# A change to a kernel

A Trainium2 kernel in raw Bass. Each change is traced through the code before it is run; then its result is given, and at the end why.

## The inputs

From the reference program:

~~~python
D_MODEL = 1024
BATCH = 1
SEQ = 512
DEPTH = 2
DEC_BATCH = 8
DEC_SEQ = 1
PAST_LEN = 4096
PAGE_SIZE = 128
N_EVEN = (DEPTH + 1) // 2
N_ODD = DEPTH // 2
CHUNK = 64
CONV_W = 4
EPS = 1e-6
DN_HEADS = 4
DN_DK = 128
DN_DV = 128
DN_QK = DN_HEADS * DN_DK
DN_V = DN_HEADS * DN_DV
DN_CONV_DIM = 2 * DN_QK + DN_V
SSM_HEADS = 8
SSM_P = 64
SSM_INNER = SSM_HEADS * SSM_P
SSM_GROUPS = 2
SSM_N = 128
SSM_CONV_DIM = SSM_INNER + 2 * SSM_GROUPS * SSM_N
MIX_EVEN = DN_V + SSM_INNER
IN_EVEN = DN_CONV_DIM + 2 * DN_HEADS + DN_V + SSM_INNER + SSM_CONV_DIM + SSM_HEADS
GLA_HEADS = 4
GLA_DK = 128
GLA_DV = 256
GLA_K = GLA_HEADS * GLA_DK
GLA_V = GLA_HEADS * GLA_DV
GLA_LR = 16
GLA_NORMALIZER = 16.0
IN_ODD = 2 * GLA_K + 2 * GLA_V + GLA_LR
PEER_HEADS = 8
PEER_DQ = 256
PEER_NKEYS = 128
PEER_TOPK = 16
PEER_N = PEER_NKEYS * PEER_NKEYS
PEER_BLOCK = 256
kernel_name = "hybrid_gdn_ssd_gla_peer_step"
~~~

The reference program's inputs, by name, type and shape:

~~~text
x_prompt: float32 [1, 512, 1024]
x_sample: float32 [8, 1, 1024]
state_dn_conv: float32 [1, 8, 3, 1536]
state_dn: float32 [1, 8, 4, 128, 128]
state_ssm_conv: float32 [1, 8, 3, 1024]
state_ssm: float32 [1, 8, 8, 64, 128]
state_gla: float32 [1, 8, 4, 128, 256]
ln_mix: float32 [2, 1024]
ln_ffn: float32 [2, 1024]
ln_final: float32 [1024]
w_in_even: float32 [1, 1024, 3600]
w_out_even: float32 [1, 1024, 1024]
dn_conv_w: float32 [1, 4, 1536]
dn_a_log: float32 [1, 4]
dn_dt_bias: float32 [1, 4]
dn_norm_w: float32 [1, 128]
ssm_conv_w: float32 [1, 4, 1024]
ssm_conv_b: float32 [1, 1024]
ssm_a_log: float32 [1, 8]
ssm_dt_bias: float32 [1, 8]
ssm_d: float32 [1, 8]
ssm_norm_w: float32 [1, 512]
w_in_odd: float32 [1, 1024, 3088]
gla_w_gate2: float32 [1, 16, 512]
gla_b_gate: float32 [1, 512]
gla_norm_w: float32 [1, 256]
w_out_odd: float32 [1, 1024, 1024]
peer_w_q: float32 [2, 1024, 2048]
peer_keys1: float32 [2, 8, 128, 128]
peer_keys2: float32 [2, 8, 128, 128]
peer_u: float32 [2, 16384, 1024]
peer_v: float32 [2, 16384, 1024]
~~~

## The kernel

This version passes the check below. Parts that the changes do not touch are left out, as marked.

~~~python
import concourse.bass as bass
from concourse import mybir
from contextlib import ExitStack
P = 128
D = 1024
KD = D // P
NP_TOK = 512
NS_TOK = 8
T = 520
EPS = 1e-6
NKEY = 128
TOPK = 16
PH = 8
NEXP = NKEY * NKEY
NPICK = PH * TOPK
RING = 7
SMALL = 8
DIAGS = 4
WSLOTS = 3
STEPS = 138
LEVELS = 7
GC = 32
BIG = 1e30
IDENT, ONES, CAUSAL, STRICT, LEVEL0 = 0, 1, 2, 3, 4
GLAMASK = LEVEL0 + LEVELS
NMASK = GLAMASK + 1
NLOADS = 11
GEMMS = [("even_in", 28), ("even_out", 8), ("query0", 16), ("odd_in", 24), ("odd_out", 8), ("query1", 16)]
BLOCKS = dict(GEMMS)
BASE = {name: sum(b for _, b in GEMMS[:k]) for k, (name, _) in enumerate(GEMMS)}
NBLOCKS = sum(BLOCKS.values())
S = 4
PAIR_AT = (0, 256)
PAIR_N = (256, 264)
MAXN = 264
TILE_AT = (0, 128, 256, 384, 512)
ROWS = (P, P, P, P, NS_TOK)
ORDER = [(name, p) for names in (("even_in", "even_out", "query0"), ("odd_in", "odd_out", "query1"))
         for p in range(2) for name in names]
FIRST_BLOCK = {k: sum(BLOCKS[n] for n, _ in ORDER[:i]) for i, k in enumerate(ORDER)}
UNITS = [(L, t) for L in range(2) for t in (0, 1, S, 2, 3)]
COUNT = [NS_TOK if t == S else NPICK for _, t in UNITS]
FIRST = [sum(COUNT[:u]) for u in range(len(UNITS) + 1)]
HSLOT = (0, 1, 0, 1, 2)
BEFORE = {u: [v for v in range(u) if HSLOT[UNITS[v][1]] == HSLOT[UNITS[u][1]]][-1:] for u in range(len(UNITS))}
END = 1 << 30
EVEN_B, ODD_A, ODD_B = 0, 260, 521
RATE = 6
TOPK_AT = [(-1, 1, -1), (0, 5, 127), (209, 6, 255), (237, 6, 263), (264, 5, 391),
           (423, 3, 519), (521, 5, 647), (723, 6, 775), (751, 6, 783), (785, 3, 911)]
def even_slot(p, off):
    return min(EVEN_B + off, FIRST[2] - 1) if p else -1
def odd_slot(p, off):
    return min(ODD_B + off, FIRST[7] - 1) if p else min(ODD_A + off, FIRST[5] - 1)
def topk_slot(u, off):
    at, _, limit = TOPK_AT[u]
    return -1 if u == 0 else min(at + off, limit)
def step_off(u, i):
    return 5 + i // TOPK_AT[u][1]
def done_off(j):
    return (KD * j + KD - 1) // RATE
E_NORM, E_IN, E_GATE, E_L2, E_SCAN, E_SCAN_LEN = 0, 8, 46, 52, 56, 37
E_SAMPLE, E_MIX, E_OUT, E_QUERY = 130, 162, 169, 186
O_NORM, O_IN, O_GK, O_SCAN, O_SCAN_LEN = 0, 13, 46, 54, 18
O_SAMPLE = 90
O_MIX, O_OUT, O_QUERY = (91, 130), (99, 138), (116, 155)
class Strand:
    def __init__(self, work):
        self.work = work
        self.slot = next(work, END)
    def upto(self, now):
        while self.slot <= now:
            self.slot = next(self.work, END)
def build_program(nc, io):
    f32, u32 = mybir.dt.float32, mybir.dt.uint32
    ALU = mybir.AluOpType
    ACT = mybir.ActivationFunctionType
    X = mybir.AxisListType.X
    with ExitStack() as ctx:
        def sb(name, shape, dt=f32):
            return ctx.enter_context(nc.sbuf_tensor(name, shape, dt))
        sems = {}
        def sem(name):
            if name not in sems:
                sems[name] = ctx.enter_context(nc.semaphore(name))
            return sems[name]
# ... lines 87 to 90 left out
        iota = sb("iota", [P, TOPK])
        oneh = sb("oneh", [P, NS_TOK * NS_TOK])
        eps = sb("eps", [P, 4])
        conv_w = sb("conv_w", [P, 20, 4])
# ... lines 95 to 101 left out
        ps = ctx.enter_context(nc.psum_tensor("ps", [P, 8, 512], f32))
        ident = masks[:, IDENT, :]
        ones = masks[:, ONES, :]
        causal = masks[:, CAUSAL, :]
        def mask4(k):
            return masks[:, k:k + 1, :].to_broadcast([P, 4, P])
        def bank4(bank):
            return ps[:, bank, :].rearrange("p (h i) -> p h i", h=4)
        ring = sb("ring", [P, RING, 2 * D])
        htok = sb("htok", [P, 3, D])
        otok = sb("otok", [P, D])
        diag = sb("diag", [P, DIAGS, P])
        picked = sb("picked", [P, 2, NPICK], u32)
        gates = sb("gates", [P, 2, NPICK])
        ids = sb("ids", [P, 2, NPICK])
        tail_gate = sb("tail_gate", [P, NS_TOK])
        tail_pick = sb("tail_pick", [P, NS_TOK], u32)
        pre = sb("pre", [P, SMALL])
        act_v = sb("act_v", [P, SMALL])
        gated = sb("gated", [P, SMALL])
        hT = sb("hT", [P, KD, MAXN])
        state = sb("state", [P, 1024])
# ... lines 124 to 126 left out
        KEEP = 8912
        keep = sb("keep", [P, KEEP])
        SCRATCH = 11400
        scratch = sb("scratch", [P, SCRATCH])
        class Region:
            def __init__(self, of, size, at=0):
                self.of, self.at, self.end = of, at, size
            def take(self, *shape, dt=f32):
# ... lines 135 to 140 left out
                if dt != f32:
                    v = v.bitcast(dt)
                if len(shape) == 2:
                    v = v.rearrange("p (a b) -> p a b", a=shape[0])
                if len(shape) == 3:
# ... lines 146 to 227 left out
        FINAL = ((0, 256, 7, 792), (256, 128, 9, 916), (384, 136, 10, END - 1))
        def norm_no(k, p):
            return 8 + p if k == 4 else 4 * (k // 2) + 2 * p + k % 2
        def norm_cols(k, p):
            return FINAL[p][0:2] if k == 4 else (PAIR_AT[p], PAIR_N[p])
        def norm_slot(k, p):
            if k == 4:
                return lambda off: FINAL[p][3] + off if p < 2 else END - 1
            if k < 2:
                base = E_NORM if k == 0 else E_OUT
                return lambda off: even_slot(p, base + off)
            base = O_NORM if k == 2 else O_OUT[p]
            return lambda off: odd_slot(p, base + off)
        def square_off(k, c):
            return c if k % 2 == 0 else done_off(c) + 1
        def even_scan(n):
            return lambda off: even_slot(n // 2, E_SCAN + E_SCAN_LEN * (n % 2) + off)
        def odd_scan(n):
            return lambda off: odd_slot(n // 2, O_SCAN + O_SCAN_LEN * (n % 2) + off)
        block = ctx.enter_context(nc.Block())
        @block.sync
        def _(sp):
            n = 0
            for dst, src in ((masks[:, :, :], io["masks"]), (xT[:, :, :], io["xT"]), (ln[:, :, :], io["ln"]),
# ... lines 252 to 255 left out
                             (a_log[:, :], io["a_log"].to_broadcast([P, 12]))):
                sp.dma_start(dst, src).then_inc(sem("params"), 16)
                n += 1
            assert n == NLOADS
# ... lines 260 to 267 left out
        def _(pool):
            LAG = RING
            def even(p):
                def at(off):
                    return even_slot(p, off + LAG)
# ... lines 273 to 280 left out
                for n in (2 * p, 2 * p + 1):
                    slot = even_scan(n)
                    for l in range(1, LEVELS):
                        yield -1 if not p else slot(8 + 2 * (l - 1) + LAG)
                        pool.wait_ge(sem("n_ready"), n + 1)
                        if 6 * n + l > 4:
# ... lines 287 to 309 left out
                def at(off):
                    return odd_slot(p, off + LAG)
# ... lines 312 to 330 left out
                yield at(O_QUERY[p])
                pool.wait_ge(sem("h_ready"), norm_no(3, p) + 1)
                pool.dma_start(keys, io["keys"][1]).then_inc(sem("keys_loaded"), 16)
            def mixers():
                for layer in (even, odd):
                    for p in range(2):
                        yield from layer(p)
                for p in range(3):
                    yield norm_slot(4, p)(20 + LAG)
                    pool.wait_ge(sem("h_ready"), norm_no(4, p) + 1)
                    c0, n = norm_cols(4, p)
                    pool.dma_start(io["o_y"][:, :, c0:c0 + n], y_out[p]).then_inc(sem("y_stored"), 16)
            pool.iota(iota[:, :], pattern=[[1, TOPK]], base=0, channel_multiplier=0,
                      allow_small_or_imprecise_dtypes=True).then_inc(sem("iota_ready"), 1)
            front = Strand(mixers())
            front.upto(-1)
            for u, (L, t) in enumerate(UNITS):
                if t == S:
                    pool.wait_ge(sem("tail_chosen"), L + 1)
                else:
                    pool.wait_ge(sem("chosen"), u + 1)
                for k in range(COUNT[u]):
                    g = FIRST[u] + k
                    index = tail_pick[:, k:k + 1] if t == S else picked[:, HSLOT[t], k:k + 1]
                    if g >= RING:
                        pool.wait_ge(sem("v_done"), g - RING + 1)
                    pool.indirect_dma_start(
                        out=ring[:, g % RING, :], out_offset=None, in_=io["uv"][L],
                        in_offset=bass.IndirectOffsetOnAxis(ap=index, axis=0)).then_inc(sem(f"uv_loaded{g % RING}"), 16)
                    front.upto(g)
            front.upto(END - 1)
            pool.wait_ge(sem("conv_stored"), 32)
            pool.wait_ge(sem("even_stored"), 64)
            pool.wait_ge(sem("gla_stored"), 16)
            pool.wait_ge(sem("gla_chunk_stored0"), 32)
            pool.wait_ge(sem("gla_chunk_stored1"), 32)
            pool.wait_ge(sem("y_stored"), 48)
        @block.tensor
        def _(pe):
            def mm(out, lhsT, rhs, start=True, stop=True):
                return pe.matmul(out, lhsT, rhs, start=start, stop=stop)
            def norm(k, p):
                n = norm_cols(k, p)[1]
                yield norm_slot(k, p)(square_off(k, KD - 1) + 1)
                pe.wait_ge(sem("squares_added"), (norm_no(k, p) + 1) * KD)
                mm(ps[:, 2, 0:n], ones, nacc[:, 0:n]).then_inc(sem("ssq_ready"), 1)
            def gemm(name, p, slot, off, norm):
                n = PAIR_N[p]
                yield slot(p, off)
                pe.wait_ge(sem("h_ready") if norm is not None else sem("mix_ready"),
                           norm_no(norm, p) + 1 if norm is not None else 2 * (name == "odd_out") + p + 1)
                for j in range(BLOCKS[name]):
                    b = FIRST_BLOCK[name, p] + j
# ... lines 384 to 392 left out
            def scan_even(n):
                slot = even_scan(n)
                at = 128 * (n % 2)
                def col(b):
                    return conv[:, b, at:at + P]
# ... lines 398 to 408 left out
                for h in range(4):
                    last = mm(ps[:, 6, h * P:(h + 1) * P], beta[:, n, h:h + 1].to_broadcast([P, P]), ident)
                last.then_inc(sem("rows_ready"), 1)
                yield slot(6)
# ... lines 413 to 422 left out
                for h in range(4):
                    last = pe.transpose(ps[:, 3, h * P:(h + 1) * P], col(4 + h), ident)
                last.then_inc(sem("kk_ready"), 1)
                yield slot(9)
                pe.wait_ge(sem("p0_ready"), n + 1)
                for h in range(4):
                    last = pe.transpose(ps[:, 7, h * P:(h + 1) * P], pmat[:, h, :], ident)
                last.then_inc(sem("x0_ready"), 1)
                yield slot(10)
                for h in range(4):
                    last = pe.transpose(ps[:, 4, h * P:(h + 1) * P], col(8 + h), ident)
                last.then_inc(sem("kk_ready"), 1)
                for l in range(1, LEVELS):
# ... lines 436 to 448 left out
                    if l == 2:
                        for j in range(2):
                            mm(ps[:, 5, j * P:(j + 1) * P], col(16 + j), col(18 + j))
                        for j in range(2):
                            pe.transpose(ps[:, 5, 256 + j * P:256 + (j + 1) * P], col(16 + j), ident)
                    if l == 3:
                        for b in range(4):
                            last = pe.transpose(ps[:, 6, b * P:(b + 1) * P], col(12 + b), ident)
                        last.then_inc(sem("ssm_mm"), 1)
                    if l < LEVELS - 1:
# ... lines 459 to 495 left out
            ROW_BANK = (2, 3, 6, 7)
            def sample_even():
                def slot(off):
                    return even_slot(1, E_SAMPLE + off)
# ... lines 500 to 632 left out
                def slot(off):
                    return odd_slot(1, O_SAMPLE + off)
# ... lines 635 to 659 left out
            def odd(p):
# ... lines 661 to 689 left out
                last.then_inc(sem("sums_ready"), 1)
                yield from gemm("odd_out", p, odd_slot, O_OUT[p], None)
                yield from norm(3, p)
                yield from gemm("query1", p, odd_slot, O_QUERY[p], 3)
            def mixers():
                pe.wait_ge(sem("params"), 16 * NLOADS)
                for layer in (even, odd):
                    for p in range(2):
                        yield from layer(p)
                for p in range(3):
                    yield from norm(4, p)
            def choice():
                for u, (L, t) in enumerate(UNITS):
                    rows, p = ROWS[t], t >= 2
                    at = TILE_AT[t] - PAIR_AT[p]
# ... lines 705 to 710 left out
                    if t == 3:
                        pe.wait_ge(sem("dotted"), FIRST[u - 1])
                    for k in range(2 * PH):
                        if k % 4 == 0:
# ... lines 715 to 719 left out
                    for c in range(KD):
                        last = pe.transpose(ps[0:rows, 4 + c // 4, (c % 4) * P:(c % 4 + 1) * P], hT[:, c, at:at + rows], ident)
                    last.then_inc(sem("htok_mm"), 1)
                    if t == S:
# ... lines 724 to 726 left out
                        for side in range(2):
                            last = pe.transpose(ps[:, 7, side * NS_TOK:(side + 1) * NS_TOK], ids[0:NS_TOK, side, :],
                                                ident[0:NS_TOK, 0:NS_TOK])
                        last.then_inc(sem("tail_mm"), 1)
            def spread(L, b):
                if b >= 2:
                    pe.wait_ge(sem("dotted"), FIRST[5 * L + 2] + b - 1)
                for h in range(2):
                    last = mm(ps[:, 4 + 2 * (b % 2) + h, :], ident[0:NS_TOK, b:b + 1].to_broadcast([NS_TOK, P]),
                              htok[0:NS_TOK, 2, 512 * h:512 * h + 512])
                last.then_inc(sem("spread"), 1)
            front, choose = Strand(mixers()), Strand(choice())
            front.upto(-1)
            choose.upto(-1)
            for u, (L, t) in enumerate(UNITS):
                if t == S:
                    pe.wait_ge(sem("tail_chosen"), L + 1)
                    pe.wait_ge(sem("htok_ready"), u + 2)
                    spread(L, 0)
                    spread(L, 1)
                if u:
                    pe.wait_ge(sem("added"), u)
                for k in range(COUNT[u]):
                    g = FIRST[u] + k
                    pe.wait_ge(sem("weighed"), g + 1)
                    for h in range(2):
                        if t == S:
                            out, weight = ps[0:NS_TOK, h, :], diag[:, g % DIAGS, 0:NS_TOK]
                        else:
                            out, weight = ps[:, h, :], diag[:, g % DIAGS, :]
                        last = mm(out, weight, ring[:, g % RING, D + 512 * h:D + 512 * h + 512], k == 0, k == COUNT[u] - 1)
                    last.then_inc(sem("v_done"), 1)
                    if t == S and k + 2 < NS_TOK:
                        spread(L, k + 2)
                    front.upto(g)
                    choose.upto(g)
                pe.wait_ge(sem("otok_ready"), u + 1)
                rows = ROWS[t]
                for c in range(KD):
                    out = ps[:, 0, c * rows:(c + 1) * rows] if t == S else ps[:, c // 4, (c % 4) * P:(c % 4 + 1) * P]
                    last = pe.transpose(out, otok[0:rows, c * P:(c + 1) * P], ident[0:rows, 0:rows])
                last.then_inc(sem("out_mm"), 1)
            front.upto(END - 1)
        @block.scalar
        def _(act):
            def f(out, in_, func, **k):
                return act.activation(out, in_, func, **k)
            def square(k, p, c):
                c0, n = norm_cols(k, p)
                q = norm_no(k, p)
                if k == 4:
                    act.wait_ge(sem("added"), FINAL[p][2])
                elif k % 2:
                    act.wait_ge(sem("gemm_free"), FIRST_BLOCK[("even_out", "odd_out")[k // 2], p] + c + 1)
                elif k:
                    act.wait_ge(sem("added"), (2, 5)[p])
                if q * KD + c > 1:
                    act.wait_ge(sem("squares_added"), q * KD + c - 1)
                f(nsq[:, c % 2, 0:n], xT[:, c, c0:c0 + n], ACT.Square).then_inc(sem("squares_ready"), 1)
            def root(k, p):
                n = norm_cols(k, p)[1]
                act.wait_ge(sem("ssq_ready"), norm_no(k, p) + 1)
                f(nrt[:, 0:n], ps[:, 2, 0:n], ACT.Sqrt, scale=1.0 / D, bias=eps[:, 0:1]).then_inc(sem("root_ready"), 1)
            def norm(k, p):
                slot = norm_slot(k, p)
                for c in range(KD):
                    yield slot(square_off(k, c))
                    square(k, p, c)
                yield slot(square_off(k, KD - 1) + 2)
                root(k, p)
            def copy(name, p, j, dst):
                b = FIRST_BLOCK[name, p] + j
                act.wait_ge(sem("gemm_done"), b + 1)
                f(dst, ps[:, 2 + b % 2, 0:PAIR_N[p]], ACT.Copy).then_inc(sem("gemm_free"), 1)
            def query_copies(L, p, slot, off):
                for j in range(2 * PH):
                    yield slot(p, off + done_off(j) + 1)
                    if p and j == 0:
                        for name, count in ((("even_stored", 64),), (("gla_chunk_stored0", 32), ("gla_chunk_stored1", 32)))[L]:
                            act.wait_ge(sem(name), count)
                    copy(f"query{L}", p, j, query[:, j, 0:PAIR_N[p]])
            def roots(count, out, in_, scale, e):
                act.wait_ge(sem("sums_ready"), count)
                f(out, in_, ACT.Sqrt, scale=scale, bias=eps[:, e:e + 1]).then_inc(sem("roots_ready"), 1)
            def scan_even(n):
                slot = even_scan(n)
# ... lines 813 to 817 left out
                for l in range(1, LEVELS):
                    yield slot(12 + 3 * (l - 1))
                    act.wait_ge(sem("vt_mm"), 6 * n + l)
                    f(vt, bank4(2), ACT.Copy).then_inc(sem("vt_ready"), 1)
                yield slot(29)
                act.wait_ge(sem("wt_mm"), n + 1)
                f(wt, bank4(7), ACT.Copy, scale=-1.0).then_inc(sem("wt_ready"), 1)
                yield slot(30)
                act.wait_ge(sem("vn_mm"), n + 1)
                f(vn, bank4(2), ACT.Copy).then_inc(sem("vn_ready"), 1)
            def even(p):
                n = PAIR_N[p]
                yield from norm(0, p)
                for j in range(28):
# ... lines 832 to 836 left out
                    else:
                        copy("even_in", p, j, gz[:, j - 20, 0:n])
                    if j % 4 == 1 and 4 < j < 24:
                        i = j // 4 - 1
                        act.wait_ge(sem("conv_done"), 20 * p + 4 * i + 4)
# ... lines 842 to 862 left out
                act.wait_ge(sem("gates_abs"), p + 1)
                f(g_abs[:, r], g_abs[:, r], ACT.Exp, scale=-1.0).then_inc(sem("gates_exp"), 1)
                if p == 0:
                    f(neg_a, a_log[:, :], ACT.Exp)
# ... lines 867 to 888 left out
            def scan_odd(n):
                slot = odd_scan(n)
                yield slot(1)
                act.wait_ge(sem("dm_ready"), n + 1)
                f(e_q, dm, ACT.Exp)
                f(e_k, dm, ACT.Exp, scale=-1.0)
                f(e_b, bt, ACT.Exp)
                f(dl, dl, ACT.Exp).then_inc(sem("exps_ready"), 1)
                yield slot(3)
                act.wait_ge(sem("v_mm"), n + 1)
                f(vtok, ps[:, 3:5, :].rearrange("p b (v i) -> p (b v) i", v=4), ACT.Copy).then_inc(sem("vtok_ready"), 1)
            def odd(p):
                n = PAIR_N[p]
# ... lines 902 to 907 left out
                act.wait_ge(sem("glr_ones"), p + 1)
                f(glrT[0:16, 0:n], ps[0:16, 4, 0:n], ACT.Copy).then_inc(sem("glr_ready"), 1)
                yield odd_slot(p, O_GK + 4)
                act.wait_ge(sem("gk_abs"), p + 1)
                f(gk2, gk2, ACT.Exp, scale=-1.0).then_inc(sem("act_gk"), 1)
                if p:
                    f(sm_a2, sm_a2, ACT.Exp, scale=-1.0).then_inc(sem("act_gk"), 1)
                act.wait_ge(sem("act_gk"), (1, 4)[p])
                f(gk2, gk2, ACT.Ln, bias=eps[:, 2:3]).then_inc(sem("act_gk"), 1)
                if p:
                    f(sm_a2, sm_a2, ACT.Ln, bias=eps[:, 2:3]).then_inc(sem("act_gk"), 1)
                    yield odd_slot(p, O_GK + 5)
                    act.wait_ge(sem("sm_gk"), 1)
                    f(sm_a, sm_a, ACT.Exp, scale=1.0 / 16).then_inc(sem("sm_alpha"), 1)
                for i in range(2):
                    yield from scan_odd(2 * p + i)
# ... lines 924 to 937 left out
            def mixers():
                act.wait_ge(sem("params"), 16 * NLOADS)
                act.wait_ge(sem("eps_ready"), 1)
                for layer in (even, odd):
                    for p in range(2):
                        yield from layer(p)
                for p in range(3):
                    yield from norm(4, p)
            def choice():
                for u, (L, t) in enumerate(UNITS):
                    rows = ROWS[t]
                    yield topk_slot(u, 4)
                    act.wait_ge(sem("score_mm"), u + 1)
                    if u:
                        act.wait_ge(sem("chosen"), u)
                    f(score[0:rows].rearrange("p (b k) i -> p b (k i)", b=4), ps[0:rows, 4:8, :], ACT.Copy)\
                        .then_inc(sem("score_ready"), 1)
                    yield topk_slot(u, 6)
                    act.wait_ge(sem("htok_mm"), u + 1)
                    for v in BEFORE[u]:
                        act.wait_ge(sem("dotted"), FIRST[v + 1])
                    f(htok[0:rows, HSLOT[t], :].rearrange("p (b i) -> p b i", b=2), ps[0:rows, 4:6, :], ACT.Copy)\
                        .then_inc(sem("htok_ready"), 1)
                    yield topk_slot(u, step_off(u, 122))
                    act.wait_ge(sem("best_diff"), u + 1)
                    f(diff[0:rows], diff[0:rows], ACT.Exp).then_inc(sem("best_exp"), 1)
            front, choose = Strand(mixers()), Strand(choice())
            front.upto(-1)
            choose.upto(-1)
            for u, (L, t) in enumerate(UNITS):
                for k in range(COUNT[u]):
                    g = FIRST[u] + k
                    s = g % SMALL
                    act.wait_ge(sem("dotted"), g + 1)
                    f(act_v[:, s:s + 1], pre[:, s:s + 1], ACT.Gelu_apprx_tanh).then_inc(sem("gelu_done"), 1)
                    act.wait_ge(sem("gelu_done"), g + 1)
                    gate = tail_gate[:, k:k + 1] if t == S else gates[:, HSLOT[t], k:k + 1]
                    f(gated[:, s:s + 1], act_v[:, s:s + 1], ACT.Copy, scale=gate).then_inc(sem("gated"), 1)
                    act.wait_ge(sem("gated"), g + 1)
                    if g >= DIAGS:
                        act.wait_ge(sem("v_done"), g - DIAGS + 1)
                    if t == S:
                        dst, src = diag[:, g % DIAGS, 0:NS_TOK], oneh[:, k * NS_TOK:(k + 1) * NS_TOK]
                    else:
                        dst, src = diag[:, g % DIAGS, :], ident
                    f(dst, src, ACT.Copy, scale=gated[:, s:s + 1]).then_inc(sem("weighed"), 1)
                    front.upto(g)
                    choose.upto(g)
                act.wait_ge(sem("v_done"), FIRST[u + 1])
                if u:
                    act.wait_ge(sem("out_mm"), u)
                rows = ROWS[t]
                f(otok[0:rows].rearrange("p (b i) -> p b i", b=2), ps[0:rows, 0:2, :], ACT.Copy).then_inc(sem("otok_ready"), 1)
            front.upto(END - 1)
        @block.vector
        def _(dve):
            tt, stt, tsc, cp = dve.tensor_tensor, dve.scalar_tensor_tensor, dve.tensor_scalar, dve.tensor_copy
            SUB, ADD, MUL = ALU.subtract, ALU.add, ALU.mult
            scale = float(P) ** -0.5
            def signal(name):
                dve.drain()
                dve.sem_inc(sem(name), 1)
            def bc(v, n):
                return v.rearrange("p (k a) -> p k a", a=1).to_broadcast([P, v.shape[1], n])
            def at_end(v):
                return v[:, :, P - 1:P]
            def add_square(k, p, c):
                n = norm_cols(k, p)[1]
                dve.drain()
                dve.wait_ge(sem("squares_ready"), norm_no(k, p) * KD + c + 1)
                if c == 0:
                    cp(nacc[:, 0:n], nsq[:, 0, 0:n]).then_inc(sem("squares_added"), 1)
                else:
                    tt(nacc[:, 0:n], nacc[:, 0:n], nsq[:, c % 2, 0:n], ADD).then_inc(sem("squares_added"), 1)
            def scale_rows(k, p):
                c0, n = norm_cols(k, p)
# ... lines 1014 to 1016 left out
                dve.wait_ge(sem("root_ready"), norm_no(k, p) + 1)
                if k == 0 and p or k == 2:
                    dve.wait_ge(sem("htok_mm"), (2, None, 5, 7)[k + p - (k == 0)] if k else 2)
                dve.reciprocal(nrt[:, 0:n], nrt[:, 0:n])
                dve.drain()
                out = y_out[p] if k == 4 else hT
                for c in range(KD):
                    if c == 4:
                        yield slot(off + 1)
                    last = stt(out[:, c, 0:n], xT[:, c, c0:c0 + n], ln[:, k, c:c + 1], nrt[:, 0:n], MUL, MUL)
                last.then_inc(sem("h_ready"), 1)
            def norm(k, p):
                slot = norm_slot(k, p)
                for c in range(KD):
                    yield slot(square_off(k, c) + 1)
                    add_square(k, p, c)
                yield from scale_rows(k, p)
            def residual(name, p, k):
                c0, n = PAIR_AT[p], PAIR_N[p]
                slot = norm_slot(k, p)
                for j in range(KD):
# ... lines 1038 to 1040 left out
                    x = xT[:, j, c0:c0 + n]
                    tt(x, ps[:, 2 + b % 2, 0:n], x, ADD).then_inc(sem("gemm_free"), 1)
                    if j:
                        add_square(k, p, j - 1)
# ... lines 1045 to 1047 left out
            def conv_block(p, j):
# ... lines 1049 to 1056 left out
                else:
                    cp(hist[:, j, :], x[:, 256:259])
                tsc(y, x[:, 3:259], conv_w[:, j, 3:4], conv_b[:, j:j + 1], MUL, ADD)
                for s in range(1, 4):
                    dve.drain()
                    last = stt(y, x[:, 3 - s:259 - s], conv_w[:, j, 3 - s:4 - s], y, MUL, ADD)
                last.then_inc(sem("conv_done"), 1)
            def conv_sample():
                def wcol(k):
                    return conv_w[:, :, k:k + 1].to_broadcast([P, 20, NS_TOK])
# ... lines 1067 to 1069 left out
                for k in range(3):
                    tt(tmp_c, buf_c[:, k], wcol(k), MUL)
                    dve.drain()
                    tt(acc_c, acc_c, tmp_c, ADD)
                    cp(new_c[:, k], x_new if k == 2 else buf_c[:, k + 1])
                    dve.drain()
                tt(conv[:, :, 256:264], acc_c, conv_b[:, :].rearrange("p (n a) -> p n a", a=1).to_broadcast([P, 20, NS_TOK]), ADD)
                signal("conv_done")
            def l2_scale(p, r):
                n = PAIR_N[p]
                for b in range(0, 4, 2):
                    yield even_slot(p, E_L2 + 2 + 2 * r + b // 2)
                    if b == 0:
                        dve.wait_ge(sem("roots_ready"), 4 * p + r + 1)
                    v = sq8[:, 4 * r + b:4 * r + b + 2, 0:n]
                    dve.reciprocal(v, v)
                    dve.drain()
                    x = conv[:, 4 * r + b:4 * r + b + 2, 0:n]
                    tt(x, x, v, MUL)
                signal("l2_done")
# ... lines 1090 to 1103 left out
            def gates_even_end(p):
                count = 2 + p
                r = slice(2 * p, 2 * p + count)
                dve.wait_ge(sem("gates_act"), p + 1)
                tt(g_sp[:, r], g_sp[:, r], g_abs[:, r], ADD)
                if p == 0:
                    tsc(neg_a, neg_a, -1.0, None, MUL)
                dve.drain()
                tt(g12[:, r], g_sp[:, r, 0:12], neg_a.rearrange("p (a c) -> p a c", a=1).to_broadcast([P, count, 12]), MUL)
                signal("g_ready")
            def scan_even(n):
                slot = even_scan(n)
                at = 128 * (n % 2)
                def cols(a, b):
                    return conv[:, a:b, at:at + P]
# ... lines 1119 to 1124 left out
                dve.drain()
                tsc(dec, dec, 0.0, None, ALU.min).then_inc(sem("dec_ready"), 1)
                tt(kb, cols(4, 8), bank4(6), MUL).then_inc(sem("kb_ready"), 1)
                yield slot(6)
# ... lines 1129 to 1194 left out
            ROW_BANK = (2, 3, 6, 7)
            def sample_even():
                def slot(off):
                    return even_slot(1, E_SAMPLE + off)
                S_ = slice(256, 264)
# ... lines 1200 to 1337 left out
            def chunks(v):
                return v.rearrange("p h (c i) -> p (h c) i", i=GC)
# ... lines 1340 to 1376 left out
            def sample_odd():
                def slot(off):
                    return odd_slot(1, O_SAMPLE + off)
                yield slot(0)
                tsc(sm_q, oproj[:, 0:4, 256:264], scale, None, MUL).then_inc(sem("sm_q_ready"), 1)
                dve.wait_ge(sem("sm_alpha"), 1)
                for q in range(4):
# ... lines 1384 to 1403 left out
            def mix_odd(p):
                n = PAIR_N[p]
                signal("mixed")
                for b in range(0, 4, 2):
# ... lines 1408 to 1411 left out
                    for k in range(2 * b, 2 * b + 4):
                        stt(hT[:, k, 0:n], hT[:, k, 0:n], head_w[:, 9 + k % 2:10 + k % 2], o_r[:, k // 2, 0:n], MUL, MUL)
                yield odd_slot(p, O_MIX[p] + 5)
                dve.wait_ge(sem("gz_ready"), 3 + p)
# ... lines 1416 to 1418 left out
            def odd(p):
                yield from norm(2, p)
                dve.memset(glrT[0:17, :], 1.0)
                signal("glr_ones")
                yield from gates_odd(p)
                for i in range(2):
                    yield from scan_odd(2 * p + i)
                if p:
                    yield from sample_odd()
                yield from mix_odd(p)
                yield from residual("odd_out", p, 3)
            def mixers():
                for c, v in enumerate((EPS, P * EPS, 1.0)):
                    dve.memset(eps[:, c:c + 1], v)
                dve.memset(g_raw, 0.0)
                dve.memset(oneh[:, :], 0.0)
                dve.drain()
                dve.memset(oneh[:, 0:NS_TOK * NS_TOK:NS_TOK + 1], 1.0)
                signal("eps_ready")
                dve.wait_ge(sem("params"), 16 * NLOADS)
# ... lines 1439 to 1443 left out
            def topk_step(u, i):
                L, t = UNITS[u]
                rows = ROWS[t]
                R = slice(0, rows)
                if i == 0:
                    dve.wait_ge(sem("score_ready"), u + 1)
                if i < 80:
                    part, k = divmod(i, 16)
                    src, vals, idx = score[R, k, :], topv[R, k, :], topi[R, k, :]
                elif 82 <= i < 122:
                    part, k = divmod(i - 82, 8)
                    src, vals, idx = cand[R, k, :], bests[R, k, :], bestj[R, k, :]
                else:
                    part, k = None, 0
                if k == 0:
                    dve.drain()
                if part == 0:
                    dve.max(vals[:, 0:8], src)
                elif part == 1:
                    dve.max_index(idx[:, 0:8], vals[:, 0:8], src)
                elif part == 2:
                    dve.match_replace(out=src, in_to_replace=vals[:, 0:8], in_values=src, imm_value=-3e38)
                elif part == 3:
                    dve.max(vals[:, 8:16], src)
                elif part == 4:
                    dve.max_index(idx[:, 8:16], vals[:, 8:16], src)
                elif i == 80:
                    cp(topf[R], topi[R])
                elif i == 81:
                    v = topv[R].rearrange("p (h s) a -> p h s a", s=2)
                    tt(cand[R].rearrange("p h (a b) -> p h a b", a=TOPK),
                       v[:, :, 0, :].rearrange("p h (a b) -> p h a b", b=1).to_broadcast([rows, PH, TOPK, TOPK]),
                       v[:, :, 1:2, :].to_broadcast([rows, PH, TOPK, TOPK]), ADD)
                elif i == 122:
                    tt(diff[R], bests[R], bests[R, :, 0:1].to_broadcast([rows, PH, TOPK]), SUB)\
                        .then_inc(sem("best_diff"), 1)
                elif i < 133:
                    side, j = divmod(i - 123, 5)
                    op, by = ((ALU.logical_shift_right, 4), (ALU.bitwise_and, 15))[side]
                    e4 = eq[R].rearrange("p h (k a) -> p h k a", a=TOPK)
                    if j == 0:
                        tsc(posu[R], bestj[R], by, None, op)
                    elif j == 1:
                        cp(posf[R], posu[R])
                    elif j == 2:
                        tt(eq[R].rearrange("p h (k a) -> p (h k) a", a=TOPK),
                           posf[R].rearrange("p h (k a) -> p (h k) a", a=1).to_broadcast([rows, NPICK, TOPK]),
                           iota[R].rearrange("p (k a) -> p k a", k=1).to_broadcast([rows, NPICK, TOPK]), ALU.is_equal)
                    elif j == 3:
                        of = topf[R].rearrange("p (h s) a -> p h s a", s=2)[:, :, side:side + 1, :]
                        tt(e4, e4, of.to_broadcast([rows, PH, TOPK, TOPK]), MUL)
                    else:
                        dve.reduce_sum(ids[R, side, :], eq[R].rearrange("p h (k a) -> p (h k) a", a=TOPK), axis=X)
                elif i == 133:
                    dst = ids[R, 0, :] if t == S else picked[R, HSLOT[t], :]
                    stt(dst, ids[R, 0, :], float(NKEY), ids[R, 1, :], MUL, ADD)
                elif i == 134:
                    dve.wait_ge(sem("best_exp"), u + 1)
                    dve.reduce_sum(ssum[R], diff[R], axis=X)
                elif i == 135:
                    dve.reciprocal(ssum[R], ssum[R])
                elif i == 136:
                    for v in BEFORE[u]:
                        if t != S:
                            dve.wait_ge(sem("weighed"), FIRST[v + 1])
                    dst = ids[R, 1, :] if t == S else gates[R, HSLOT[t], :]
                    tt(dst.rearrange("p (h k) -> p h k", h=PH), diff[R],
                       ssum[R].rearrange("p (h a) -> p h a", a=1).to_broadcast([rows, PH, TOPK]), MUL)
                elif i == 137:
                    dve.sem_inc(sem("chosen"), 1)
            def choice():
                for u, (L, t) in enumerate(UNITS):
                    if u == 0:
                        dve.wait_ge(sem("iota_ready"), 1)
                    for i in range(STEPS):
                        yield topk_slot(u, step_off(u, i))
                        topk_step(u, i)
                    if t == S:
                        yield topk_slot(u, step_off(u, STEPS - 1) + 1)
                        dve.wait_ge(sem("tail_mm"), L + 1)
                        for v in BEFORE[u]:
                            dve.wait_ge(sem("weighed"), FIRST[v + 1])
                        cp(tail_pick[:, :], ps[:, 7, 0:NS_TOK])
                        cp(tail_gate[:, :], ps[:, 7, NS_TOK:2 * NS_TOK])
                        signal("tail_chosen")
            def add_out(u):
                dve.wait_ge(sem("out_mm"), u + 1)
                t = UNITS[u][1]
                x = xT[:, :, TILE_AT[t]:TILE_AT[t] + ROWS[t]]
                if t == S:
                    y = ps[:, 0, 0:KD * NS_TOK].rearrange("p (c b) -> p c b", c=KD)
                else:
                    y = ps[:, 0:2, :].rearrange("p b (c i) -> p (b c) i", c=4)
                tt(x, x, y, ADD).then_inc(sem("added"), 1)
            front, choose = Strand(mixers()), Strand(choice())
            front.upto(-1)
            choose.upto(-1)
            for u, (L, t) in enumerate(UNITS):
                if t != S:
                    dve.wait_ge(sem("htok_ready"), u + 1)
                for k in range(COUNT[u]):
                    g = FIRST[u] + k
                    if t == S:
                        dve.wait_ge(sem("spread"), L * NS_TOK + k + 1)
                        h = ps[:, 4 + 2 * (k % 2):6 + 2 * (k % 2), :]
                    else:
                        h = htok[:, HSLOT[t], :]
                    dve.wait_ge(sem(f"uv_loaded{g % RING}"), 16 * (g // RING + 1))
                    x = ring[:, g % RING, 0:D]
                    if t == S:
                        x = x.rearrange("p (b i) -> p b i", b=2)
                    stt(x, x, 1.0, h, MUL, MUL, accum_out=pre[:, g % SMALL:g % SMALL + 1]).then_inc(sem("dotted"), 1)
                    if k == 1 and u:
                        add_out(u - 1)
                    front.upto(g)
                    choose.upto(g)
            add_out(len(UNITS) - 1)
            front.upto(END - 1)
INPUTS = dict(
    masks=(P, NMASK, P), xT=(P, KD, T), ln=(P, 5, KD), conv_w=(P, 20, 4), conv_b=(P, 20), small_w=(P, KD, 16),
    glr_w=(P, KD, 16), head_w=(P, 16), gate2=(17, 512), small_b=(1, 16), a_log=(1, 12),
    conv_buf=(P, 3, 20, NS_TOK), s_dn=(P, 32 * P), s_ssm=(P, NS_TOK * 512), s_gla=(P, 32 * 256),
    keys0=(P, 16, NKEY), keys1=(P, 16, NKEY), weights=(NBLOCKS, P, D),
    uv0=(NEXP, 2 * D), uv1=(NEXP, 2 * D))
OUTPUTS = dict(
    o_y=(P, KD, T), o_conv_p=(P, 3, 20), o_conv_s=(P, 3, 20, NS_TOK), o_dn=(P, 9, 512), o_ssm=(P, 9, 512),
    o_gla=(P, 9, 1024))
def constant_masks():
    import numpy as np
    r, c = np.arange(P)[:, None], np.arange(P)[None, :]
    m = [r == c, r == r + 0 * c, c >= r, c > r]
    for l in range(LEVELS):
        s = 1 << l
        m.append((r // (2 * s) == c // (2 * s)) & (r // s < c // s))
    m.append((r // GC == c // GC) & (c >= r))
    return np.ascontiguousarray(np.stack(m, axis=1).astype(np.float32))
def kernel(**inp):
# ... lines 1581 to 1583 left out
    A = {k: np.asarray(v) for k, v in inp.items()}
    f = np.ascontiguousarray
    def rows(w):
        return w.reshape(KD, P, -1).transpose(1, 0, 2)
    def blocks(w):
        return w.reshape(KD, P, -1, P).transpose(2, 1, 0, 3).reshape(-1, P, D)
    def cols(v):
        return v.reshape(-1, P).T
# ... lines 1592 to 1599 left out
    ins = dict(
# ... lines 1601 to 1611 left out
        gate2=np.concatenate([A["gla_w_gate2"][0], A["gla_b_gate"]], axis=0),
        small_b=np.concatenate([A["dn_dt_bias"][0], A["ssm_dt_bias"][0], zero(4, np.float32)])[None],
        a_log=np.concatenate([A["dn_a_log"][0], A["ssm_a_log"][0]])[None],
        conv_buf=conv_buf.reshape(NS_TOK, 3, 20, P).transpose(3, 1, 2, 0),
        s_dn=A["state_dn"][0].transpose(2, 0, 1, 3).reshape(P, -1),
# ... lines 1617 to 1628 left out
    io = {k: nc.dram_tensor("in_" + k, s, f32, kind="ExternalInput").ap() for k, s in INPUTS.items()}
    for k, s in INPUTS.items():
        assert ins[k].shape == s and ins[k].dtype == np.float32, (k, ins[k].shape, s)
    io.update({k: nc.dram_tensor("out_" + k, s, f32, kind="ExternalOutput").ap() for k, s in OUTPUTS.items()})
    for k in ("keys", "uv"):
# ... lines 1634 to 1638 left out
    new = r["out_o_conv_s"].transpose(3, 1, 2, 0).reshape(1, NS_TOK, 3, 2560)
    dn = r["out_o_dn"].reshape(P, 9, 4, P).transpose(1, 2, 0, 3)[None]
    ssm = r["out_o_ssm"].reshape(P, 9, 8, 64).transpose(1, 2, 3, 0)[None]
    gla = r["out_o_gla"].reshape(P, 9, 4, 256).transpose(1, 2, 0, 3)[None]
    return (f(y[None, :NP_TOK]), f(y[NP_TOK:, None]), f(tail[..., :1536]), f(dn[:, :1]), f(tail[..., 1536:]),
            f(ssm[:, :1]), f(gla[:, :1]), f(new[..., :1536]), f(dn[:, 1:]), f(new[..., 1536:]), f(ssm[:, 1:]),
            f(gla[:, 1:]))
~~~

## The check

Each version is built for the chip and then run in the instruction-level simulator with its race detector on. The run must end, and the outputs must be finite and agree with the reference within bounds. A version can fail by a data race, a semaphore race, a deadlock, NaN or inf, wrong values, a read of memory that it has not written, or a refusal by the build. The simulator fills memory that was never written with NaN and refuses most reads of bytes that still belong to an earlier tile.

## Change 1, to the kernel above

~~~diff
--- before.py
+++ after.py
@@ -41,6 +41,10 @@
 UNITS = [(L, t) for L in range(2) for t in (0, 1, S, 2, 3)]
 COUNT = [NS_TOK if t == S else NPICK for _, t in UNITS]
 FIRST = [sum(COUNT[:u]) for u in range(len(UNITS) + 1)]
+ASIDE = [t != S and u < 8 and k % 4 == 2 for u, (_, t) in enumerate(UNITS) for k in range(COUNT[u])]
+SUMMED = [sum(ASIDE[:g]) for g in range(len(ASIDE) + 1)]
+TURNED = [g - n for g, n in enumerate(SUMMED)]
+HAS_ASIDE = [any(ASIDE[FIRST[u]:FIRST[u + 1]]) for u in range(len(UNITS))]
 HSLOT = (0, 1, 0, 1, 2)
 BEFORE = {u: [v for v in range(u) if HSLOT[UNITS[v][1]] == HSLOT[UNITS[u][1]]][-1:] for u in range(len(UNITS))}
 END = 1 << 30
@@ -352,8 +356,10 @@
                 for k in range(COUNT[u]):
                     g = FIRST[u] + k
                     index = tail_pick[:, k:k + 1] if t == S else picked[:, HSLOT[t], k:k + 1]
-                    if g >= RING:
-                        pool.wait_ge(sem("v_done"), g - RING + 1)
+                    if g >= RING and ASIDE[g - RING]:
+                        pool.wait_ge(sem("side_done"), SUMMED[g - RING + 1])
+                    elif g >= RING:
+                        pool.wait_ge(sem("v_done"), TURNED[g - RING + 1])
                     pool.indirect_dma_start(
                         out=ring[:, g % RING, :], out_offset=None, in_=io["uv"][L],
                         in_offset=bass.IndirectOffsetOnAxis(ap=index, axis=0)).then_inc(sem(f"uv_loaded{g % RING}"), 16)
@@ -748,14 +754,16 @@
                     pe.wait_ge(sem("added"), u)
                 for k in range(COUNT[u]):
                     g = FIRST[u] + k
-                    pe.wait_ge(sem("weighed"), g + 1)
-                    for h in range(2):
-                        if t == S:
-                            out, weight = ps[0:NS_TOK, h, :], diag[:, g % DIAGS, 0:NS_TOK]
-                        else:
-                            out, weight = ps[:, h, :], diag[:, g % DIAGS, :]
-                        last = mm(out, weight, ring[:, g % RING, D + 512 * h:D + 512 * h + 512], k == 0, k == COUNT[u] - 1)
-                    last.then_inc(sem("v_done"), 1)
+                    if not ASIDE[g]:
+                        pe.wait_ge(sem("weighed"), TURNED[g + 1])
+                        d = TURNED[g] % DIAGS
+                        for h in range(2):
+                            if t == S:
+                                out, weight = ps[0:NS_TOK, h, :], diag[:, d, 0:NS_TOK]
+                            else:
+                                out, weight = ps[:, h, :], diag[:, d, :]
+                            last = mm(out, weight, ring[:, g % RING, D + 512 * h:D + 512 * h + 512], k == 0, k == COUNT[u] - 1)
+                        last.then_inc(sem("v_done"), 1)
                     if t == S and k + 2 < NS_TOK:
                         spread(L, k + 2)
                     front.upto(g)
@@ -973,17 +981,21 @@
                     act.wait_ge(sem("gelu_done"), g + 1)
                     gate = tail_gate[:, k:k + 1] if t == S else gates[:, HSLOT[t], k:k + 1]
                     f(gated[:, s:s + 1], act_v[:, s:s + 1], ACT.Copy, scale=gate).then_inc(sem("gated"), 1)
-                    act.wait_ge(sem("gated"), g + 1)
-                    if g >= DIAGS:
-                        act.wait_ge(sem("v_done"), g - DIAGS + 1)
-                    if t == S:
-                        dst, src = diag[:, g % DIAGS, 0:NS_TOK], oneh[:, k * NS_TOK:(k + 1) * NS_TOK]
-                    else:
-                        dst, src = diag[:, g % DIAGS, :], ident
-                    f(dst, src, ACT.Copy, scale=gated[:, s:s + 1]).then_inc(sem("weighed"), 1)
+                    if not ASIDE[g]:
+                        act.wait_ge(sem("gated"), g + 1)
+                        d = TURNED[g]
+                        if d >= DIAGS:
+                            act.wait_ge(sem("v_done"), d - DIAGS + 1)
+                        if t == S:
+                            dst, src = diag[:, d % DIAGS, 0:NS_TOK], oneh[:, k * NS_TOK:(k + 1) * NS_TOK]
+                        else:
+                            dst, src = diag[:, d % DIAGS, :], ident
+                        f(dst, src, ACT.Copy, scale=gated[:, s:s + 1]).then_inc(sem("weighed"), 1)
                     front.upto(g)
                     choose.upto(g)
-                act.wait_ge(sem("v_done"), FIRST[u + 1])
+                if HAS_ASIDE[u]:
+                    continue
+                act.wait_ge(sem("v_done"), TURNED[FIRST[u + 1]])
                 if u:
                     act.wait_ge(sem("out_mm"), u)
                 rows = ROWS[t]
@@ -1505,7 +1517,7 @@
                 elif i == 136:
                     for v in BEFORE[u]:
                         if t != S:
-                            dve.wait_ge(sem("weighed"), FIRST[v + 1])
+                            dve.wait_ge(sem("gated"), FIRST[v + 1])
                     dst = ids[R, 1, :] if t == S else gates[R, HSLOT[t], :]
                     tt(dst.rearrange("p (h k) -> p h k", h=PH), diff[R],
                        ssum[R].rearrange("p (h a) -> p h a", a=1).to_broadcast([rows, PH, TOPK]), MUL)
@@ -1522,10 +1534,26 @@
                         yield topk_slot(u, step_off(u, STEPS - 1) + 1)
                         dve.wait_ge(sem("tail_mm"), L + 1)
                         for v in BEFORE[u]:
-                            dve.wait_ge(sem("weighed"), FIRST[v + 1])
+                            dve.wait_ge(sem("gated"), FIRST[v + 1])
                         cp(tail_pick[:, :], ps[:, 7, 0:NS_TOK])
                         cp(tail_gate[:, :], ps[:, 7, NS_TOK:2 * NS_TOK])
                         signal("tail_chosen")
+            def add_v(g):
+                u = [v for v in range(len(UNITS)) if FIRST[v] <= g][-1]
+                weight = gated[:, g % SMALL:g % SMALL + 1]
+                dve.wait_ge(sem("gated"), g + 1)
+                if SUMMED[g] == SUMMED[FIRST[u]]:
+                    if u:
+                        dve.wait_ge(sem("out_mm"), u)
+                    last = tsc(otok[:, :], ring[:, g % RING, D:2 * D], weight, None, MUL)
+                else:
+                    last = stt(otok[:, :], ring[:, g % RING, D:2 * D], weight, otok[:, :], MUL, ADD)
+                last.then_inc(sem("side_done"), 1)
+            def join_out(u):
+                dve.wait_ge(sem("v_done"), TURNED[FIRST[u + 1]])
+                dve.wait_ge(sem("side_done"), SUMMED[FIRST[u + 1]])
+                x = otok.rearrange("p (b i) -> p b i", b=2)
+                tt(x, x, ps[:, 0:2, :], ADD).then_inc(sem("otok_ready"), 1)
             def add_out(u):
                 dve.wait_ge(sem("out_mm"), u + 1)
                 t = UNITS[u][1]
@@ -1541,6 +1569,9 @@
             for u, (L, t) in enumerate(UNITS):
                 if t != S:
                     dve.wait_ge(sem("htok_ready"), u + 1)
+                if t == S:
+                    add_v(FIRST[u] - 2)
+                    join_out(u - 1)
                 for k in range(COUNT[u]):
                     g = FIRST[u] + k
                     if t == S:
@@ -1553,6 +1584,10 @@
                     if t == S:
                         x = x.rearrange("p (b i) -> p b i", b=2)
                     stt(x, x, 1.0, h, MUL, MUL, accum_out=pre[:, g % SMALL:g % SMALL + 1]).then_inc(sem("dotted"), 1)
+                    if g >= 2 and ASIDE[g - 2] and not (t == S and k == 0):
+                        add_v(g - 2)
+                    if k == 0 and u and t != S and HAS_ASIDE[u - 1]:
+                        join_out(u - 1)
                     if k == 1 and u:
                         add_out(u - 1)
                     front.upto(g)
~~~

### Trace

1. The diff, hunk by hunk.
 - Tables `ASIDE`, `SUMMED`, `TURNED`, `HAS_ASIDE`.
 - Pool: ring slots are released by `side_done` or by a renumbered `v_done`.
 - PE: aside picks are skipped; `weighed`, `diag` and `v_done` are numbered by `TURNED`; banks 0 and 1.
 - ACT: no `diag` for aside picks, and no `otok` copy for units with them.
 - `topk_step` 136 and the tail copy wait on `gated` instead of `weighed`.
 - New DVE functions `add_v` (reads `ring`, `gated`; writes `otok`; increments `side_done`) and `join_out` (reads banks 0-1, writes `otok`, increments `otok_ready`).
 - Calls of both before the tail loop and inside the DVE loop.

2. Tables. COUNT is 128,128,8,128,128,128,128,8,128,128, so FIRST is 0,128,256,264,392,520,648,776,784,912,1040. Aside units are 0,1,3,4,5,6, with k = 2,6,...,126, 32 per unit. `SUMMED[128]`=32, `TURNED[128]`=96, `TURNED[256]`=192, `TURNED[264]`=200. `SUMMED` has 1041 entries, so index g+1 is always valid. Picks 0 and 127 are never aside, so `k == 0` and `k == COUNT[u] - 1` still open and close each PSUM group.

3. Is every aside pick summed once? In unit 0, `add_v(2)` comes at g=4, `add_v(122)` at 124, and `add_v(126)` at g=128, before `join_out(0)`. Before tail unit 2 the code calls `add_v(254)` and `join_out(1)`. At its k=0 the guard `not (t == S and k == 0)` stops a second call, and at k=1 g-2=255 is not aside. Unit 7 does the same with 774. At unit 3, k=0, g-2=262 is a tail pick, and `HAS_ASIDE[2]` is false. At g=520, `add_v(518)` and `join_out(4)` run. Unit 8 has no join for unit 7, whose copy ACT makes. Each is summed once.

4. PE and ACT numbering. For g=3, TURNED[3]=2: ACT writes `diag` slot 2 as the third increment, and PE waits `TURNED[4]`=3 and reads slot 2. For d=4, ACT waits `v_done` >= 1, the matmul that read slot 0. At g=255, d=191 and PE waits 192. The counts agree.

5. Can a gather overwrite a ring row still in use? Gather 9 waits `SUMMED[3]`=1, which `add_v(2)` gives. Dot 2 is older on DVE, and `add_v` also waits `gated` >= 3, which follows `dotted` >= 3. Gather 261 waits `SUMMED[255]`=64, given by `add_v(254)`. Gather 10 waits `TURNED[4]`=3, pick 3's matmul. That closes the ring.

6. Does `add_v` read stale `otok`? DVE needs more than program order for a read after its own write; the Trainium skill's page "VectorE: DVE Perf Modes" measures stale reads between consecutive ops, which a semaphore or one intervening op removes. `add_v(6)` waits `gated` >= 7, which ACT gives after `dotted` >= 7, the increment of dot 6. Dot 6 stands behind `add_v(2)`, issued after dot 4, on a strict FIFO with its pipe drain, and at least four long dots lie between. The printed code counts one later increment for earlier DVE results too (`last.then_inc(sem("h_ready"), 1)`). The same chain covers 250 to 254. `join_out` follows `add_v` directly, but waits `side_done` to `SUMMED[FIRST[u + 1]]`, which names that very write.

7. Small slots. `gated[:, g % 8]` is rewritten for g+8 only after dot g+8; gather g+7 already waited `side_done` of g, and dot g+7 waited for that gather. `pre` slot g is rewritten by dot g+8, whose gather waited pick g+1: via `side_done` this includes `gated` >= g+2, via `v_done` it includes `weighed`. Both lie after gelu g.

8. Who may write `otok`? The first `add_v` of unit u waits `out_mm` >= u, so PE has finished transposing the former contents. In unit 3 that includes ACT's eight rows for unit 2. ACT in units 2, 7, 8, 9 waits `out_mm` >= u too. `tsc` writes all of `otok` before any `stt` reads it, so no unwritten bytes are read.

9. Banks 0 and 1. `join_out` waits `v_done` to `TURNED[FIRST[u + 1]]`; PE next writes those banks in the transposes behind `otok_ready` >= u+1. PE's next unit waits `added` >= u+1. No overlap follows, and ACT no longer reads the banks in those units.

10. Is `otok_ready` with two incrementing engines a semaphore race? Increments 1 and 2 are DVE's, 3 ACT's, 4-7 DVE's, 8-10 ACT's. ACT's third comes after `out_mm` >= 2, which needs PE past `otok_ready` >= 2. DVE's fourth follows `add_out(2)` with `out_mm` >= 3. The eighth follows `out_mm` >= 7. No two are concurrent. `side_done` has one producer.

11. Weaker waits on `gated`. `gates` and `tail_gate` are read only by the ACT instruction that increments `gated`, so FIRST[v+1] of them covers every read. `picked` and `tail_pick` are read by gathers whose dots precede.

12. Can it deadlock? At `join_out(1)` DVE has finished slots to 255; `v_done` 192 needs only ACT and PE strands up to slot 254. At g=520 DVE has finished 519, likewise. `add_out(u - 1)` at k=1 needs `out_mm`, after `join_out` at k=0 or before the tail loop.

13. Pool strand work is placed at off+`LAG`, after gather off+7. It formerly needed `v_done` of pick off, so DVE only through dot off. With off aside it now needs dot off+2, thus DVE strands through off+1. Would a DVE wait at off or off+1 want that Pool work? In the even scan, level 1 sits at scan offset 8, while ACT's `vt_mm` for it is at 12, two slots beyond the new reach; later levels spread as 2 against 3. `keys` at `O_QUERY[p]` serve a later choice. The final stores fall in units 8-9, without aside picks, or after unit 9. The deciding lines of other Pool loads (even, odd, sample parts) are left out.

14. Operands. `weight` is [P,1] fp32 in SBUF, a legal pointer scalar. `join_out` has one PSUM input and one SBUF input; shapes are [P,2,512] on both. `otok.rearrange` is taken on the whole tensor rather than on `otok[...]`, and the programming model writes `tensor.rearrange`. All start at partition 0, so quadrants match. Sums stay fp32; only the order changes.

15. Weighing. No printed line gives a race, a lost pick or a cycle. The riskiest new access is the read-modify-write of `otok` in `add_v`, closed by `dve.wait_ge(sem("gated"), g + 1)` and, at the join, by the `side_done` wait. The remaining doubt is the shortened Pool slack of step 13 in unseen lines. The forecast is that the version will pass.

Verdict before the run: it passes the check (chance of passing: 80 in 100).

### Result

The version passed the check. It also gave the right result on a Trainium2 chip.

## Why change 1 passed

A near version deadlocked:

~~~text
DeadlockException: Deadlock detected!
simulate(): machine quiescent with 23 timeline(s) still parked — deadlock:
  Core 0: ACT waits for DVE, DVE waits for PE, PE waits for ACT.
  Core 0: ACT is stuck at I-13387 (Activation, kernel.py:781): dotted (Sem191) i
~~~

From that version to this one:

~~~diff
--- before.py
+++ after.py
@@ -1570,4 +1570,7 @@
                 if t != S:
                     dve.wait_ge(sem("htok_ready"), u + 1)
+                if t == S:
+                    add_v(FIRST[u] - 2)
+                    join_out(u - 1)
                 for k in range(COUNT[u]):
                     g = FIRST[u] + k
@@ -1582,7 +1585,7 @@
                         x = x.rearrange("p (b i) -> p b i", b=2)
                     stt(x, x, 1.0, h, MUL, MUL, accum_out=pre[:, g % SMALL:g % SMALL + 1]).then_inc(sem("dotted"), 1)
-                    if g >= 2 and ASIDE[g - 2]:
+                    if g >= 2 and ASIDE[g - 2] and not (t == S and k == 0):
                         add_v(g - 2)
-                    if k == 0 and u and HAS_ASIDE[u - 1]:
+                    if k == 0 and u and t != S and HAS_ASIDE[u - 1]:
                         join_out(u - 1)
                     if k == 1 and u:
~~~

The easiest place to break is the hand-over into a tail unit. PE ends the unit before it with `pe.wait_ge(sem("otok_ready"), u + 1)` and its transposes, and only then reaches `spread(L, 0)`. DVE's first tail dot waits `sem("spread")`. Because `join_out(u - 1)` now gives `otok_ready` for units 1 and 6, DVE must issue it before that dot. The lines `if t == S: add_v(FIRST[u] - 2)` and `join_out(u - 1)` do so, and the two guards prevent a second call.

The near version called both only after the `stt` of k=0. For unit 1, DVE would wait for spread 1, PE for `otok_ready` >= 2, and that increment stood behind DVE's wait. ACT, already at the tail's first pick, waits for `dotted`, which matches the message. "DVE waits for PE" fits `spread`. The message names no semaphore for PE; likely it is `otok_ready`, and "PE waits for ACT" likely reflects that ACT also increments it in other units.

In the kernel before the change ACT made the `otok` copies of units 1 and 6 before its first wait for a tail dot, so the cycle was absent. The deciding rule comes from the code: on an in-order queue, a signal must not stand behind a wait that the signal's own consumer serves only after it has received the signal. The joins made at k=0 of units 1, 4, 5 and 6 need no such care, since the first dot there waits on no `spread`; unit 3 has no join to make, as `HAS_ASIDE[2]` is false.

The trace in hindsight. The forecast was right. Step 12 decided it: it placed the join "before the tail loop" and found its inputs available. It never wrote out why, the order `otok_ready`, then `spread`, then the first tail dot, so the central risk was only half closed. Step 6 is false in one count: "at least four long dots lie between" holds for 2 to 6 (dots 5 to 8), but between `add_v(250)` and `add_v(254)` stand three, 253 to 255; the wait on `gated` still follows dot 254. Step 13 left a doubt on omitted Pool loads; the passing run settles that no deadlock arises there. The chip result was right as well.

To carry over. When a signal moves to another engine's in-order queue, list the waits ahead of its new place and check that none is served by the waiting engine only after it has received the signal, above all where unit kinds change.
